# A change to a kernel

A Trainium2 kernel in Tile. Each change is traced through the code before it is run; then its result is given, and at the end why.

## The inputs

From the reference program:

~~~python
D_MODEL = 1024
BATCH = 1
SEQ = 256
DEPTH = 2
D_MLSTM = D_MODEL
N_MLSTM_HEADS = 4
MLSTM_HEAD_DIM = D_MLSTM // N_MLSTM_HEADS
D_CONV = D_MODEL
N_CONV_GROUPS = 8
D_MIX = D_MLSTM + D_CONV
D_IN_PROJ = 2 * D_MLSTM + 2 * D_CONV
MLSTM_CONV_K = 4
CONFORMER_CONV_K = 31
CHUNK = 128
D_FF = 4 * D_MODEL
N_ADA = 6
EPS = 1e-6
DEPTH_2 = 1
MEM_LEN = 256
RMS_EPS = 1e-6
NEG_INF = -1e30
FORCE = 1e6
POOL_WINDOWS = (2, 4, 8, 16)
POOL_GROUPS = len(POOL_WINDOWS)
POOL_GROUP_DIM = D_MODEL // 8
POOL_WIDTH = POOL_GROUPS * POOL_GROUP_DIM
NSA_HEADS = 16
NSA_KV_HEADS = 4
NSA_GROUP = NSA_HEADS // NSA_KV_HEADS
HEAD_DIM = 64
NSA_WIDTH = NSA_HEADS * HEAD_DIM
KV_WIDTH = NSA_KV_HEADS * HEAD_DIM
CMP_LEN = 32
CMP_STRIDE = 16
SEL_BLOCK = 64
N_SELECT = 16
WINDOW = 512
NSA_Q_BLOCK = 64
X_HEADS = 4
X_HEAD_DIM = 128
X_WIDTH = X_HEADS * X_HEAD_DIM
N_BUCKETS = 32
MAX_DISTANCE = 128
PEER_HEADS = 8
N_KEYS = 128
N_EXPERTS = N_KEYS * N_KEYS
PEER_QDIM = 256
PEER_HALF = PEER_QDIM // 2
def setup_inputs(seed=0):
    out = dict(first_inputs(seed))
    for name, value in second_inputs(seed + 1).items():
        if name != "x":
            out[name + "_2"] = value
    return out
def setup_inputs(seed=0):
    import zlib
    import numpy as np
    out = dict(_drawn_inputs(seed))
    spreads = {}
    factors = {'b_conv_m': 5.224,
     'g_mh': 3.716,
     'b_dw': 3.966,
     'g_cn': 2.967,
     'b_cn': 8.0,
     'pe_k_2': 64.0,
     'g_mem_2': 8.0,
     'g_ffn_2': 5.874,
     'rel_bias_2': 3.061,
     'pool_scale_2': 3.895}
    for name, (base, spread) in spreads.items():
        noise = np.random.default_rng([zlib.crc32(name.encode()), seed]).standard_normal(out[name].shape)
        drawn = base * np.exp(spread * noise) if base else spread * noise
        out[name] = __import__('jax').numpy.asarray(drawn.astype(out[name].dtype))
    for name, factor in factors.items():
        out[name] = (out[name] * factor).astype(out[name].dtype)
    return out
~~~

## The kernel

This version passes the check below. Parts that the changes do not touch are left out, as marked.

~~~python
import math
from contextlib import ExitStack
import concourse.bass as bass
import concourse.tile as tile
from concourse import mybir
from concourse._compat import with_exitstack
F32 = mybir.dt.float32
F32R = mybir.dt.float32r
U32 = mybir.dt.uint32
AF = mybir.ActivationFunctionType
OP = mybir.AluOpType
PSUM = bass.MemoryType.PSUM
P = 128
T = 256
D = 1024
KC = 8
L1 = 2
N_B = 101
STORE = 56
EPS = 1e-6
COLS = {}
NCOL = 0
# ... lines 23 to 31 left out
CONST = {}
NCONST = 0
# ... lines 34 to 36 left out
class Stream:
    RAW, HI, LO = 4, 4, 3
    def __init__(self, nc, pool):
        self.nc, self.pool = nc, pool
        self.units = []
        self.n_dma = self.n_hi = self.n_lo = self.n_use = 0
        self.raw, self.hi, self.lo = {}, {}, {}
        self.sub = nc.vector
    def add(self, ap):
        self.units.append(ap)
    def pump(self):
        nc, n = self.nc, len(self.units)
        while True:
            moved = False
            while self.n_dma < n and self.n_dma < self.n_lo + self.RAW:
                t = self.pool.tile([P, KC, P], F32, name="wraw", tag="wraw", bufs=self.RAW)
# ... lines 53 to 57 left out
            if i < self.n_dma and i < self.n_use + self.HI:
                self.hi[i] = self.pool.tile([P, KC, P], F32R, name="whi", tag="whi", bufs=self.HI)
# ... lines 60 to 63 left out
            if i < self.n_hi and i < self.n_use + self.LO:
                self.lo[i] = self.pool.tile([P, KC, P], F32R, name="wlo", tag="wlo", bufs=self.LO)
                self.sub.tensor_tensor(out=self.lo[i], in0=self.raw.pop(i), in1=self.hi[i].bitcast(F32),
                                       op=OP.subtract)
                self.n_lo += 1
                moved = True
            if not moved:
                break
    def next(self):
        self.pump()
        i = self.n_use
        assert i < self.n_lo
        self.n_use += 1
        return self.hi.pop(i), self.lo.pop(i)
@with_exitstack
def build(ctx: ExitStack, tc: tile.TileContext, A, out, stop=None):
    nc = tc.nc
    ctx.enter_context(tc.manual_schedule())
    const = ctx.enter_context(tc.tile_pool(name="const", bufs=1))
    wp = ctx.enter_context(tc.tile_pool(name="wp", bufs=1))
    act = ctx.enter_context(tc.tile_pool(name="act", bufs=11))
    sm = ctx.enter_context(tc.tile_pool(name="sm", bufs=2))
    ps = ctx.enter_context(tc.tile_pool(name="ps", bufs=1, space=PSUM))
    dram = ctx.enter_context(tc.tile_pool(name="dram", bufs=1, space=bass.MemoryType.DRAM))
    b1_stack = ExitStack()
    b1 = b1_stack.enter_context(tc.tile_pool(name="b1", bufs=1))
    def big(name, shape=(P, KC, T), dt=F32):
        return act.tile(list(shape), dt, name=name, tag="act")
    def small(name, n=T, bufs=2):
        return sm.tile([P, n], F32, name=name, tag=name, bufs=bufs)
    def mm_bank():
        return ps.tile([P, 512], F32, name="mm", tag="mm", bufs=2)
    def aux_bank():
        return ps.tile([P, 512], F32, name="aux", tag="aux", bufs=2)
    def acc_bank():
        return ps.tile([P, 512], F32, name="acc", tag="acc", bufs=4)
    mm = nc.tensor.matmul
    sc = nc.scalar
    ve = nc.vector
    cols = const.tile([P, NCOL], F32, name="cols")
    nc.sync.dma_start(cols, A["cols"])
    def col(name, l=None, i=0, n=1):
        o, w = COLS[(name, l)] if l is not None else COLS[name]
        return cols[:, o + i:o + i + n]
    x = const.tile([P, KC, T], F32, name="x")
    nc.sync.dma_start(x, A["xT"])
    cst = const.tile([P, NCONST], F32, name="cst")
    nc.sync.dma_start(cst, A["cst"])
    def cc(name, i=0, n=None):
        o, w = CONST[name]
        return cst[:, o + i:o + i + (n or w)]
    ident = cc("ident")
    eps = const.tile([P, 1], F32, name="eps")
    nc.gpsimd.memset(eps, EPS)
    ones = {}
    for d in (1, 128, 256):
        ones[d] = const.tile([P, P], F32, name=f"ones{d}")
        nc.gpsimd.memset(ones[d], 1.0 / d)
    table = [None]
    def tab(name):
        if table[0] != name:
            sc.preload_act_table_set(name)
            table[0] = name
    LNEXP, SILU, EXP = "natural_log_exp_and_others", "silu_and_others", "exp_and_others"
    pending = []
    def flush():
        while pending:
            pending.pop(0)()
    def split_chunk(src, hi, lo):
        sc.copy(hi, src)
        pending.append(lambda: ve.tensor_tensor(out=lo, in0=src, in1=hi.bitcast(F32), op=OP.subtract))
    later = []
    def run_later():
        while later:
            later.pop(0)()
    bgq, fillq = [], []
    def step(q, n):
        while n > 0 and q:
            try:
                next(q[0])
                n -= 1
            except StopIteration:
                q.pop(0)
    def bg(n):
        step(bgq, n)
    def fill(n):
        step(fillq, n)
    def finish(g):
        for _ in g:
            pass
    ws = Stream(nc, wp)
    def three(o, hi, lo, rhs, start, stop):
        xh, xl = rhs
        mm(o, hi, xh, start=start, stop=False)
        mm(o, hi, xl, start=False, stop=False)
        mm(o, lo, xh, start=False, stop=stop)
    def unit(rhs, o, start, stop):
        flush()
        hi, lo = ws.next()
        for k in range(KC):
            three(o, hi[:, k, :], lo[:, k, :], rhs[k], start and k == 0, stop and k == KC - 1)
            if k == 3:
                run_later()
    def unit_pair(rhs, outs):
        flush()
        w = [ws.next() for _ in outs]
        for k in range(KC):
            for o, (hi, lo) in zip(outs, w):
                three(o, hi[:, k, :], lo[:, k, :], rhs[k], k == 0, k == KC - 1)
            if k == 3:
                run_later()
    def pairs(hi, lo):
        return [(hi[:, k, :], lo[:, k, :]) for k in range(KC)]
    def sum_acc(o, sq, k):
        mm(o[:, :T], ones[1], sq, start=k == 0, stop=k == KC - 1)
    def rstd_of(o):
        r = small("rs_r")
        tab(LNEXP)
        sc.activation(r, o[:, :T], AF.Ln, bias=eps, scale=1.0 / D)
        sc.activation(r, r, AF.Exp, scale=-0.5)
        return r
    def sumsq(src):
        o = aux_bank()
        for k in range(KC):
            q = small("sq", bufs=2)
            sc.activation(q, src[:, k, :], AF.Square)
            sum_acc(o, q, k)
        return o
    def modulated(src, o, scale, shift):
        r = rstd_of(o)
        hi, lo = big("h_h", dt=F32R), big("h_l", dt=F32R)
        for k in range(KC):
            t = small("ta", bufs=3)
            ve.tensor_tensor(out=t, in0=src[:, k, :], in1=r, op=OP.mult)
            h = small("tb", bufs=3)
            sc.activation(h, t, AF.Identity, bias=0.0 if shift is None else shift[:, k:k + 1],
                          scale=scale[:, k:k + 1])
            flush()
            split_chunk(h, hi[:, k, :], lo[:, k, :])
        fill(2)
        return pairs(hi, lo)
    def premod(l, g, isc):
        s = b1.tile([P, KC], F32, name="premod", tag="premod", bufs=2)
        ve.scalar_tensor_tensor(out=s, in0=mods[l][:, isc * 8:isc * 8 + 8], scalar=1.0, in1=col(g, l, n=8),
                                op0=OP.add, op1=OP.mult)
        return s
    def gated(l, g, igt):
        s = b1.tile([P, KC], F32, name="gated", tag="gated", bufs=2)
        ve.tensor_tensor(out=s, in0=mods[l][:, igt * 8:igt * 8 + 8], in1=col(g, l, n=8), op=OP.mult)
        return s
    def evict_y(o, y, k, gcol, so):
        q = small("sq", bufs=2)
        sc.activation(q, o, AF.Square)
        sc.activation(y[:, k, :], o, AF.Identity, scale=gcol[:, k:k + 1])
        sum_acc(so, q, k)
    def residual(y, so):
        r = rstd_of(so)
        fill(2)
        o = aux_bank()
        for k in range(KC):
            t = small("ta", bufs=3)
            ve.tensor_tensor(out=t, in0=y[:, k, :], in1=r, op=OP.mult)
            ve.tensor_tensor(out=x[:, k, :], in0=x[:, k, :], in1=t, op=OP.add)
            q = small("sq", bufs=2)
            sc.activation(q, x[:, k, :], AF.Square)
            sum_acc(o, q, k)
            if k % 2:
                fill(1)
        return o
    tab(SILU)
    csil = const.tile([P, KC], F32, name="csil")
    sc.activation(csil, col("c", n=8), AF.Silu)
    crep = const.tile([P, KC, 32], F32, name="crep")
    ve.tensor_copy(crep, csil[:, :, None].to_broadcast([P, KC, 32]))
    mods = [const.tile([P, 48], F32, name=f"mod{l}") for l in range(L1)]
    def ada(l, third, bank, ahead, eng):
        wt = {}
        def load(kc):
            if kc < KC:
                wt[kc] = big("wada", (P, 4, 512))
                eng.dma_start(wt[kc], A["w_ada"][l, kc * P:(kc + 1) * P, third * 2048:(third + 1) * 2048])
        for kc in range(ahead):
            load(kc)
        yield
        o = bank()
        for kc in range(KC):
            w = wt.pop(kc)
            for g in range(4):
                mm(o[32 * g:32 * g + 32, :], crep[:, kc, :], w[:, g, :], start=kc == 0, stop=kc == KC - 1,
                   tile_position=(0, 32 * g))
            load(kc + ahead)
            yield
        row = b1.tile([P, 512], F32, name="wide", tag="wide", bufs=3)
        sc.copy(row, o)
        yield
        tr = bank()
        for b in range(4):
            nc.tensor.transpose(tr[:, b * P:(b + 1) * P], row[:, b * P:(b + 1) * P], ident)
        m = mods[l][:, third * 16:(third + 1) * 16]
        src = tr.rearrange("p (b g r) -> p g b r", b=4, g=4)[:, :, :, 0]
        ve.tensor_tensor(out=m.rearrange("p (g b) -> p g b", b=4), in0=src,
                         in1=col("b_ada", l, third * 16, 16).rearrange("p (g b) -> p g b", b=4), op=OP.add)
        yield
    rvd = dram.tile([16, 384], F32, name="rvd")
    def bias_rows():
        relx = b1.tile([33, 16], F32, name="relx")
        nc.gpsimd.memset(relx[32:33, :], -1e30)
        nc.sync.dma_start(relx[0:32, :], A["rel"])
        oh = b1.tile([P, 512], F32, name="wide", tag="wide", bufs=3)[0:33, 0:384]
        nc.sync.dma_start(oh, A["buckets"])
        o = aux_bank()
        mm(o[0:16, 0:384], relx, oh, start=True, stop=True)
        rv = b1.tile([P, 512], F32, name="wide", tag="wide", bufs=3)[0:16, 0:384]
        ve.tensor_copy(rv, o[0:16, 0:384])
        nc.gpsimd.dma_start(rvd, rv)
    memo = {}
    def memory_prep():
        mt = big("mem")
        nc.gpsimd.dma_start(mt, A["memT"])
        o = sumsq(mt)
        r = rstd_of(o)
        hi, lo = big("mem_h", dt=F32R), big("mem_l", dt=F32R)
        for k in range(KC):
            t = small("tb", bufs=3)
            ve.scalar_tensor_tensor(out=t, in0=mt[:, k, :], scalar=col("g_mem_2", i=k), in1=r, op0=OP.mult, op1=OP.mult)
            split_chunk(t, hi[:, k, :], lo[:, k, :])
            flush()
        memo["h"] = pairs(hi, lo)
        memo["kv"] = big("mkv", (P, 2, 4, T))
    def memory_keys():
        for c in range(4):
            o = mm_bank()
            hi, lo = ws.next()
            for k in range(KC):
                three(o[:, :T], hi[:, k, :], lo[:, k, :], memo["h"][k], k == 0, k == KC - 1)
                if k % 2:
                    yield
            sc.copy(memo["kv"][:, 0, c, :], o[:, :T])
    def memory_values():
        outs = [mm_bank(), mm_bank()]
        for _ in token_major(memo["h"], outs, 4, 512):
            yield
        for s in range(2):
            sc.copy(memo["kv"][:, 1, 2 * s:2 * s + 2, :].rearrange("p a b -> p (a b)"), outs[s])
    def token_major(rhs, outs, n_units, n):
        per = 1024 // n
        for u in range(n_units):
# ... lines 311 to 313 left out
            for s in range(2):
                for i in range(per):
# ... lines 316 to 322 left out
                    if n == 512 or i % 2:
                        yield
    if stop is None or stop < 2:
        for l in range(L1 if stop is None else stop + 1):
            for u in range(54):
                ws.add(A["wA"][l, u])
            if l == 1 and stop is None:
                for u in range(4):
                    ws.add(A["wB"][u])
            for u in range(54, 118):
                ws.add(A["wA"][l, u])
    if stop is None or stop >= 2:
        for u in range(4 if stop is None else 0, N_B):
            ws.add(A["wB"][u])
        for j in range(STORE):
# ... lines 338 to 342 left out
    cvd = [dram.tile([D, 288], F32, name=f"cvd{l}") for l in range(L1)]
    def layer(l, xo):
        h = modulated(x, xo, premod(l, "g_pre_mix", 1), mods[l][:, 0:8])
        tab(SILU)
        wg = b1.tile([P, 24, 32], F32, name="wg", tag="wg", bufs=1)
# ... lines 348 to 354 left out
        def conv_load(c):
            if c >= KC:
                return
            r = b1.tile([P, 4, 284], F32, name="cwin", tag="cwin", bufs=2)
# ... lines 359 to 363 left out
            t = b1.tile([P, 32, 32], F32, name="ctap", tag="ctap", bufs=2)
# ... lines 365 to 367 left out
        def conv31(c):
            o = aux_bank()
            r, t = win.pop(c)
            for k in range(8):
                for g in range(4):
                    mm(o[32 * g:32 * g + 32, 0:T], t[:, g * 8 + k, :], r[:, g, 4 * k:4 * k + T], start=k == 0,
                       stop=k == 7, tile_position=(0, 32 * g))
                if k % 2:
                    yield
            conv_load(c + 2)
            sc.activation(cv[:, c, :], o[:, 0:T], AF.Identity, bias=col("b_dw", l, c), scale=0.5)
        def conv_norm(c2):
# ... lines 380 to 383 left out
            sq = b1.tile([P, 512], F32, name="wide", tag="wide", bufs=3)
# ... lines 385 to 387 left out
            s2 = b1.tile([P, 512], F32, name="wide", tag="wide", bufs=3)
# ... lines 389 to 393 left out
        for c in range(KC):
# ... lines 395 to 404 left out
            ap = b1.tile([P, 288], F32, name="apad", tag="apad", bufs=2)
# ... lines 406 to 415 left out
        def conv4(c):
            t = small("ta", bufs=3)
            xm = xms.pop(c)
            ve.tensor_scalar(t, xm[:, 0:T], col("w_conv_m", l, c * 4), col("b_conv_m", l, c), op0=OP.mult,
                             op1=OP.add)
            for k in range(1, 4):
                ve.scalar_tensor_tensor(out=t, in0=xm[:, k:k + T], scalar=col("w_conv_m", l, c * 4 + k), in1=t,
                                        op0=OP.mult, op1=OP.add)
            xc = small("tb", bufs=3)
            sc.activation(xc, t, AF.Silu)
            split_chunk(xc, xch[:, c, :], xcl[:, c, :])
        for c in range(KC):
            o = mm_bank()
            unit(h, o[:, :T], True, True)
            xm = xms[c] = b1.tile([P, 3 + T], F32, name="xm", tag="xm", bufs=3)
# ... lines 431 to 437 left out
        hg = b1.tile([P, KC], F32, name="hg", tag="hg", bufs=2)
# ... lines 439 to 455 left out
        vsum = b1.tile([P, 2, 4], F32, name="vsum", tag="vsum", bufs=1)
        for hp in range(2):
# ... lines 458 to 473 left out
        def transpose_v(c2):
            o = aux_bank()
            for j in range(2):
                c = 2 * c2 + j
                for s in range(2):
                    nc.tensor.transpose(o[:, j * T + s * P:j * T + (s + 1) * P],
                                        v[:, s, c // 2, (c % 2) * P:(c % 2 + 1) * P], ident)
            ve.tensor_copy(vT[:, 2 * c2:2 * c2 + 2, :].rearrange("p a b -> p (a b)"), o)
# ... lines 482 to 515 left out
        sc.activation(ft, ft, AF.Exp, scale=-1.0)
        sc.activation(ft, ft, AF.Ln, bias=1.0)
# ... lines 518 to 520 left out
        def scores(hd):
            so = acc_bank()
            ss.append(so)
            for k in range(2):
                kc = hd * 2 + k
                mm(so[:, 0:T], kk[:, kc, 0:P], q[:, kc, :], start=k == 0, stop=k == 1)
            for k in range(2):
                kc = hd * 2 + k
                mm(so[:, T:384], kk[:, kc, P:], q[:, kc, P:], start=k == 0, stop=k == 1)
# ... lines 530 to 540 left out
        negm = b1.tile([P, 512], F32, name="wide", tag="wide", bufs=3)[:, 0:384]
        ve.tensor_scalar(negm[:, 0:T], mx, -1.0, None, op0=OP.mult)
        ve.tensor_scalar(negm[:, T:], mx[:, P:], -1.0, None, op0=OP.mult)
        rc = b1.tile([P, 2, 4], F32, name="rc", tag="rc", bufs=1)
        ve.tensor_copy(rc, rT[:, 0:T].rearrange("p (s h r) -> p s h r", s=2, h=4)[:, :, :, 0])
        ve.tensor_tensor(out=emt, in0=bcum, in1=mx, op=OP.add)
        nv = b1.tile([P, 2, 4], F32, name="nv", tag="nv", bufs=1)
# ... lines 548 to 550 left out
        def weights(hd):
            wb = mm_bank()
            mm(wb[:, 0:384], cc("sel_b", hd * P, P), negm, start=True, stop=True)
            w = b1.tile([P, 384], F32, name="mw", tag="mw", bufs=2)
            tab(LNEXP)
            sc.activation(w[:, 0:T], wb[:, 0:T], AF.Exp, bias=rc[:, 0, hd:hd + 1])
            sc.activation(w[:, T:], wb[:, T:384], AF.Exp, bias=rc[:, 1, hd:hd + 1])
            for o in (0, T):
                nc.gpsimd.affine_select(w[:, o:o + P], w[:, o:o + P], pattern=[[1, P]], compare_op=OP.is_ge,
                                        fill=0.0, base=0, channel_multiplier=-1)
            wts.append(w)
        weights(0)
        sc.activation(emt, emt, AF.Exp, scale=-1.0)
        den = aux_bank()
        nsb = big("nsb")
        for hd in range(4):
            for s in range(2):
                ve.tensor_scalar(v[:, s, hd, :], v[:, s, hd, :], nv[:, s, hd:hd + 1], None, op0=OP.add)
            sw = b1.tile([P, 384], F32, name="msw", tag="msw", bufs=2)
            ve.scalar_tensor_tensor(out=sw, in0=ss[hd][:, 0:384], scalar=1.0 / 16, in1=wts[hd], op0=OP.mult,
                                    op1=OP.mult)
            if hd < 3:
                weights(hd + 1)
            bg(1)
            no = acc_bank()
            for e in range(2):
                mm(no[:, e * T:(e + 1) * T], v[:, 0, hd, e * P:(e + 1) * P], sw[:, 0:T], start=True, stop=False)
# ... lines 578 to 582 left out
            sq = b1.tile([P, 512], F32, name="wide", tag="wide", bufs=3)
            sc.activation(sq, no, AF.Square)
            ve.tensor_tensor(out=nsb[:, 2 * hd:2 * hd + 2, :], in0=no.rearrange("p (a b) -> p a b", a=2),
                             in1=sz[:, 2 * hd:2 * hd + 2, :], op=OP.mult)
            for e in range(2):
                mm(den[32 * hd:32 * hd + 32, T:], ones[256][:, 0:32], sq[:, e * T:(e + 1) * T], start=e == 0,
                   stop=e == 1, tile_position=(0, 32 * hd))
        dd, vv = rows[:, 0, :], rows[:, 1, :]
        sc.activation(dd, den[:, 0:T], AF.Abs)
        ve.tensor_tensor(out=dd, in0=dd, in1=emt, op=OP.max)
        ve.scalar_tensor_tensor(out=dd, in0=dd, scalar=EPS, in1=dd, op0=OP.mult, op1=OP.mult)
        ve.tensor_tensor(out=vv, in0=den[:, T:], in1=dd, op=OP.add)
# ... lines 595 to 597 left out
        sc.activation(vv, vv, AF.Exp, scale=-0.5)
        bg(4)
        hmh, hml = big("hm_h", dt=F32R), big("hm_l", dt=F32R)
        for hd in range(4):
            o = acc_bank()
            mm(o[:, 0:T], cc("sel_b", hd * P, P), vv, start=True, stop=True)
            for e in range(2):
                c = hd * 2 + e
                ve.tensor_tensor(out=nsb[:, c, :], in0=nsb[:, c, :], in1=o[:, 0:T], op=OP.mult)
                flush()
                split_chunk(nsb[:, c, :], hmh[:, c, :], hml[:, c, :])
            bg(1)
        bg(10000)
        ah, al = big("a_h", dt=F32R), big("a_l", dt=F32R)
        hm = pairs(hmh, hml)
        accs = [acc_bank() for _ in range(4)]
        yo = [accs[m // 2][:, (m % 2) * T:(m % 2 + 1) * T] for m in range(KC)]
        tab(SILU)
        for m in range(KC):
            unit(hm, yo[m], m % 2 == 0, False)
            sc.activation(cv[:, m, :], cv[:, m, :], AF.Silu, bias=col("b_cn", l, m), scale=col("g_cn", l, m))
            split_chunk(cv[:, m, :], ah[:, m, :], al[:, m, :])
        if l == 0:
            fillq.append(ada(1, 0, mm_bank, 4, nc.gpsimd))
            fill(1)
        elif stop is None:
            memory_prep()
            fillq.append(memory_keys())
        gc = gated(l, "g_post_mix", 2)
        y = big("y")
        so = aux_bank()
        for m in range(KC):
            unit(pairs(ah, al), yo[m], False, m % 2 == 1)
            if m % 2:
                evict_y(yo[m - 1], y, m - 1, gc, so)
                evict_y(yo[m], y, m, gc, so)
        xo = residual(y, so)
        h = modulated(x, xo, premod(l, "g_pre_mlp", 4), mods[l][:, 24:32])
        fill(1000)
        accs = [acc_bank() for _ in range(4)]
        yo = [accs[m // 2][:, (m % 2) * T:(m % 2 + 1) * T] for m in range(KC)]
        gc = gated(l, "g_post_mlp", 5)
        so = None
        fs = []
        def square(c, o, fh, fl):
            r = small("ta", bufs=3)
            sc.activation(r, o, AF.Relu)
            f = small("tb", bufs=3)
            sc.activation(f, r, AF.Square)
            split_chunk(f, fh[:, c, :], fl[:, c, :])
        for kg in range(4):
            fh, fl = big("f_h", dt=F32R), big("f_l", dt=F32R)
            for c in range(KC):
                if kg == 0 and c < 2:
                    if c == 0:
                        o2 = [mm_bank()[:, :T] for _ in range(2)]
# ... lines 654 to 659 left out
            if kg == 3:
                y = big("y")
                so = aux_bank()
                if l == 0:
                    fillq.append(ada(1, 1, mm_bank, 4, nc.gpsimd))
                    fill(1)
                elif stop is None:
                    fillq.append(memory_values())
            for m in range(KC):
                unit(pairs(fh, fl), yo[m], kg == 0 and m % 2 == 0, kg == 3 and m % 2 == 1)
                if kg == 3 and m % 2:
                    evict_y(yo[m - 1], y, m - 1, gc, so)
                    evict_y(yo[m], y, m, gc, so)
        return residual(y, so)
    bias_rows()
    if stop is None or stop < 2:
        finish(ada(0, 0, mm_bank, 8, nc.sync))
        xo = sumsq(x)
        for l in range(L1):
            xo = layer(l, xo)
# ... lines 680 to 682 left out
    else:
        xo = sumsq(x)
    b1_stack.close()
    if stop is not None and stop < 2:
        nc.sync.dma_start(out, x)
        return
    if stop is not None:
        memory_prep()
        finish(memory_keys())
        finish(memory_values())
    wk_stack = ctx.enter_context(ExitStack())
    wk = wk_stack.enter_context(tc.tile_pool(name="wk", bufs=1))
    wcmp = big("wcmp", (P, 2, 16, 64))
    nc.sync.dma_start(wcmp, A["wcmp"])
    pe = wk.tile([P, 2, 16], F32, name="pe")
    nc.sync.dma_start(pe, A["pe"])
    wgrp = wk.tile([P, 4, P], F32, name="wgrp")
# ... lines 700 to 702 left out
    for g2 in range(2):
        tz = big("tz", (P, KC, T))
        nc.sync.dma_start(tz, bass.AP(tensor=src.tensor, offset=src.offset + g2 * 8 * 384,
                                      ap=[[1, P], [384, 8], [1, T]]))
        tzs.append(tz)
    kcz = wk.tile([P, 4, 32], F32, name="kcz")
    nc.gpsimd.memset(kcz, 0.0)
    vcx = wk.tile([P, 2, 4, 32], F32, name="vcx")
    nc.gpsimd.memset(vcx, 0.0)
    vcr = wk.tile([P, 4, 4, 64], F32, name="vcr")
    nc.gpsimd.memset(vcr, 0.0)
    tcm = wk.tile([P, 2, 16, 32], F32, name="tcm")
    nc.gpsimd.memset(tcm, -1e30)
    up = wk.tile([P, 16 + T], F32, name="up")
# ... lines 717 to 722 left out
    def tokens(i, outs):
        tok = wk.tile([P, 4, T], F32, name="tok", tag="st", bufs=2)
# ... lines 725 to 729 left out
        blk = wk.tile([P, 16, 4, 15], F32, name="blk", tag="pt", bufs=2)
# ... lines 731 to 735 left out
    def compress(i, blk):
        o = aux_bank()
        for l in range(16):
            for hf in range(2):
# ... lines 740 to 748 left out
    def spread_vc():
        tr = aux_bank()
        for gp in range(2):
            nc.tensor.transpose(tr[:, gp * P:(gp + 1) * P], vcx[:, gp].rearrange("p a b -> p (a b)"), ident)
        for r in range(4):
            b = slice(32 * r, 32 * r + 32)
            ve.tensor_copy(vcr[b, r].rearrange("p a b -> p (a b)"), tr[b, 0:T])
# ... lines 756 to 763 left out
    bgs = wk.tile([P, 2, 3, 16], F32, name="bgs")
# ... lines 765 to 768 left out
    def spread_gates():
        tr = aux_bank()
        for t in range(2):
            nc.tensor.transpose(tr[:, t * P:(t + 1) * P], bgT[:, t * P:(t + 1) * P], ident)
        ve.tensor_scalar(bgs.rearrange("p t b h -> p t (b h)"),
                         tr[:, 0:T].rearrange("p (t n) -> p t n", t=2)[:, :, 0:48], 1.0, 0.5, op0=OP.add,
                         op1=OP.mult)
        ve.tensor_scalar(bgs[:, 0, 0, :], bgs[:, 0, 0, :], cc("has"), None, op0=OP.mult)
# ... lines 777 to 790 left out
    pct = wk.tile([P, 4, T], F32, name="pct")
    def cmp_steps(g):
# ... lines 793 to 803 left out
        p = wk.tile([P, 2, 4, 32], F32, name="pc", tag="pc", bufs=2)
# ... lines 805 to 807 left out
        m = wk.tile([P, 2, 4], F32, name="cm", tag="cm", bufs=2)
# ... lines 809 to 823 left out
    def cmp_all():
        gens = [cmp_steps(g) for g in range(4)]
        for n in range(7):
            for g in range(3, -1, -1):
                if 0 <= n - g < 4:
                    next(gens[g])
            yield
# ... lines 831 to 846 left out
    def cross():
# ... lines 848 to 851 left out
        def c1(t, h2):
            if h2 == 0:
                ps_[t] = (wk.tile([P, 4, T], F32, name="xp", tag="st", bufs=2),
                          wk.tile([P, 4], F32, name="xm4", tag="xm4", bufs=2),
                          wk.tile([P, 4], F32, name="xf4", tag="xf4", bufs=2))
# ... lines 857 to 868 left out
        def c2(t):
            p, m, f = ps_[t]
            ve.reciprocal(f, f)
            for hd in range(4):
                ve.tensor_scalar(p[:, hd, :], p[:, hd, :], f[:, hd:hd + 1], None, op0=OP.mult)
        def c3(t, h2):
            p = ps_[t][0]
            tr = aux_bank()
            for j in range(2):
                for mb in range(2):
                    nc.tensor.transpose(tr[:, (j * 2 + mb) * P:(j * 2 + mb + 1) * P],
                                        p[:, 2 * h2 + j, mb * P:(mb + 1) * P], ident)
            sc.copy(pt[:, 2 * h2:2 * h2 + 2, :, t * P:(t + 1) * P].rearrange("p a b t -> p (a b) t"),
                    tr.rearrange("p (a t) -> p a t", a=4))
        def c4(hd):
            o = aux_bank()
            for mb in range(2):
                vv = mkv[:, 1].rearrange("p a b -> p (a b)")[:, mb * 512 + hd * P:mb * 512 + (hd + 1) * P]
                mm(o[:, 0:T], vv, pt[:, hd, mb, :], start=mb == 0, stop=mb == 1)
            split_chunk(o[:, 0:T], xo2[0][:, 0, hd, :], xo2[0][:, 1, hd, :])
# ... lines 889 to 909 left out
    vt = wk.tile([P, 2, 2, T], F32, name="vt")
    for br in range(2):
# ... lines 912 to 915 left out
        for s in range(2):
            sc.copy(vt[:, br, s, :], vo[s][:, :T])
        bg(2)
    def att_scores(u):
        g, tch, rp = u
        gp = g // 2
        ns = T if tch else P
        st = wk.tile([P, 2, 2, ns], F32, name="st", tag="st", bufs=2)
        for i in range(2):
            hd = g * 4 + rp * 2 + i
            o = acc_bank()
            rhs = kz[:, g, :].rearrange("p (b s) -> p b s", b=2)[:, :, 0:ns]
            mm(o[:, 0:2 * ns], q[:, gp * 4 + rp * 2 + i, tch * P:(tch + 1) * P], rhs, start=True, stop=True)
            tz = tzs[hd // 8][:, hd % 8, ns - 1::-1]
            ve.tensor_tensor(out=st[:, i], in0=o[:, 0:2 * ns].rearrange("p (b s) -> p b s", b=2),
                             in1=tz[:, None, :].to_broadcast([P, 2, ns]), op=OP.add)
        s4 = st.rearrange("p i b s -> p (i b) s")
        m = wk.tile([P, 2, 2], F32, name="sm4", tag="sm4", bufs=3)
        m4 = m.rearrange("p i b -> p (i b)")
        ve.tensor_reduce(m4, s4, axis=mybir.AxisListType.X, op=OP.max, negate=True)
        f = wk.tile([P, 2, 2], F32, name="sf4", tag="sf4", bufs=3)
        f4 = f.rearrange("p i b -> p (i b)")
        for n in range(4):
            sc.activation(s4[:, n, :], s4[:, n, :], AF.Exp, bias=m4[:, n:n + 1], accum_out=f4[:, n:n + 1])
        return st, f
    def att_scale(u, st, f):
        g, tch, rp = u
        s4 = st.rearrange("p i b s -> p (i b) s")
        f4 = f.rearrange("p i b -> p (i b)")
        ve.reciprocal(f4, f4)
        hd = g * 4 + rp * 2
        ve.tensor_tensor(out=f, in0=f, in1=bgs[:, tch, 1:3, hd:hd + 2].rearrange("p b h -> p h b"), op=OP.mult)
        for n in range(4):
            ve.tensor_scalar(s4[:, n, :], s4[:, n, :], f4[:, n:n + 1], None, op0=OP.mult)
    def att_transpose(u, st):
        g, tch, rp = u
        nb = 2 if tch else 1
        pt = wk.tile([P, 2 * nb, 2, P], F32, name="pt", tag="pt", bufs=2)
        for b2 in range(nb):
            tr = aux_bank()
            for j in range(2):
                br, sb = (b2, j) if nb == 2 else (j, 0)
                for i in range(2):
                    nc.tensor.transpose(tr[:, (j * 2 + i) * P:(j * 2 + i + 1) * P], st[:, i, br, sb * P:(sb + 1) * P],
                                        ident)
            sc.copy(pt[:, 2 * b2:2 * b2 + 2].rearrange("p a i t -> p (a i t)"), tr)
        return pt
    onhl = []
    def att_values(u, pt):
        g, tch, rp = u
        nb = 2 if tch else 1
        gp, hf = g // 2, g % 2
        r = slice(64 * hf, 64 * hf + 64)
        o = aux_bank()
        for n in range(2 * nb):
            br, sb = (n // 2, n % 2) if nb == 2 else (n, 0)
            mm(o[r, 0:T], vt[:, br, sb, g * 64:(g + 1) * 64], pt[:, n].rearrange("p i t -> p (i t)"), start=n == 0,
               stop=False, tile_position=(0, 64 * hf))
        for i in range(2):
            mm(o[r, i * P:(i + 1) * P], vcr[:, rp * 2 + i, g, :], pct[:, g, tch * P:(tch + 1) * P], start=False,
               stop=i == 1, tile_position=(0, 64 * hf))
        c = gp * 4 + rp * 2
        o2 = o[r, 0:T].rearrange("p (i t) -> p i t", i=2)
        split_chunk(o2, onhl[0][r, c:c + 2, tch * P:(tch + 1) * P], onhl[1][r, c:c + 2, tch * P:(tch + 1) * P])
    def attention():
        onhl.extend((big("on_h", dt=F32R), big("on_l", dt=F32R)))
        us = [(g, tch, rp) for g in range(4) for rp in range(2) for tch in (1, 0)]
        n = len(us)
        sts, pts = {}, {}
        for i in range(n + 2):
            if 0 <= i - 1 < n:
                att_scale(us[i - 1], *sts[i - 1])
            if i < n:
                sts[i] = att_scores(us[i])
            yield
            if 0 <= i - 1 < n:
                pts[i - 1] = att_transpose(us[i - 1], sts.pop(i - 1)[0])
            if 0 <= i - 2 < n:
                att_values(us[i - 2], pts.pop(i - 2))
            yield
    pl2 = big("pl_hl", (P, 2, 4, T), F32R)
    plh, pll = pl2[:, 0], pl2[:, 1]
    def pool_mix(g, pl):
        o = mm_bank()
        mm(o[:, :T], wgrp[:, g, :], pl, start=True, stop=True)
        t = small("tb", bufs=3)
        sc.activation(t, o[:, :T], AF.Copy, scale=col("pool_scale_2", i=g))
        split_chunk(t, plh[:, g, :], pll[:, g, :])
    for g in range(4):
# ... lines 1005 to 1009 left out
        d = 1
        while d < w:
            b = small("pa", 16 + T, bufs=2)
            ve.tensor_tensor(out=b[:, d:], in0=a[:, d:], in1=a[:, 0:16 + T - d], op=OP.add)
            nc.gpsimd.memset(b[:, 0:d], 0.0)
            a = b
            d *= 2
        pl = small("ta", bufs=3)
        ve.scalar_tensor_tensor(out=pl, in0=a[:, 16:], scalar=1.0 / w, in1=up[:, 16:], op0=OP.mult,
                                op1=OP.subtract)
        ve.tensor_tensor(out=pl[:, 0:16], in0=a[:, 16:32], in1=cc("rcnt", g * 16, 16), op=OP.mult)
        ve.tensor_tensor(out=pl[:, 0:16], in0=pl[:, 0:16], in1=up[:, 16:32], op=OP.subtract)
        later.append(lambda g=g, pl=pl: pool_mix(g, pl))
        bg(2)
    bg(1000)
    bgq.append(attention())
    mg = big("mg")
    def merge(br, c, y):
        o = mm_bank()
        unit(h, o[:, :T], True, True)
        sg = small("sg")
        sc.activation(sg, o[:, :T], AF.Tanh, scale=0.5)
        bg(1)
        o = mm_bank()
        flush()
        y(o[:, :T], c)
        if br == 0:
            ve.scalar_tensor_tensor(out=mg[:, c, :], in0=sg, scalar=1.0, in1=o[:, :T], op0=OP.add, op1=OP.mult)
        else:
            t = small("ta", bufs=3)
            ve.scalar_tensor_tensor(out=t, in0=sg, scalar=1.0, in1=o[:, :T], op0=OP.add, op1=OP.mult)
            ve.tensor_tensor(out=mg[:, c, :], in0=mg[:, c, :], in1=t, op=OP.add)
    half = {}
    def y_half(rh, rl, key):
        def f(o, c):
            if c % 2 == 0:
                half[key] = ws.next()
            hi, lo = half[key]
            for k in range(4):
                n = (c % 2) * 4 + k
                three(o, hi[:, n, :], lo[:, n, :], (rh[:, k, :], rl[:, k, :]), k == 0, k == 3)
        return f
# ... lines 1052 to 1064 left out
    def project(c, o):
        ve.scalar_tensor_tensor(out=x[:, c, :], in0=o[:, :T], scalar=0.5, in1=x[:, c, :], op0=OP.mult, op1=OP.add)
        sq = small("sq", bufs=2)
        sc.activation(sq, x[:, c, :], AF.Square)
        later.append(lambda: sum_acc(xo, sq, c))
# ... lines 1070 to 1084 left out
    pp = ctx.enter_context(tc.tile_pool(name="pp", bufs=1))
    h = modulated(x, xo, col("g_ffn_2", n=8), None)
    sk = big("sk", (P, 16, P))
    nc.sync.dma_start(sk, A["sk"])
    iota = pp.tile([P, P], F32, name="iota")
    nc.gpsimd.iota(iota, pattern=[[1, P]], base=0, channel_multiplier=0, allow_small_or_imprecise_dtypes=True)
    sv = pp.tile([P, 2, 16, 16], F32, name="sv")
    iu = pp.tile([P, 2, 16, 16], U32, name="iu")
    icol, jcol, gcol = [pp.tile([P, T], F32, name=n) for n in ("icol", "jcol", "gcol")]
    def top16(src, val, idx):
        w = pp.tile([P, T], F32, name="tk", tag="tk", bufs=2)[:, 0:src.shape[-1]]
        ve.max(val[:, 0:8], src)
        ve.max_index(idx[:, 0:8], val[:, 0:8], src)
        ve.match_replace(w, val[:, 0:8], src, -3e38)
        ve.max(val[:, 8:16], w)
        ve.max_index(idx[:, 8:16], val[:, 8:16], w)
    def keys(grp, t, bank):
        for i in range(4):
            hp = grp * 4 + i
            top16(bank[:, i * P:(i + 1) * P], sv[:, t, hp, :], iu[:, t, hp, :])
            yield
    def route(t):
        X = mybir.AxisListType.X
        fi = pp.tile([P, 16, 16], F32, name="fi", tag="fi", bufs=1)
        ve.tensor_copy(fi, iu[:, t])
        cand = pp.tile([P, 8, 16, 16], F32, name="cand", tag="st8", bufs=2)
        s2 = sv[:, t].rearrange("p (h s) k -> p h s k", s=2)
        f2 = fi.rearrange("p (h s) k -> p h s k", s=2)
        ve.tensor_tensor(out=cand, in0=s2[:, :, 0, :, None].to_broadcast([P, 8, 16, 16]),
                         in1=s2[:, :, 1, None, :].to_broadcast([P, 8, 16, 16]), op=OP.add)
        best = pp.tile([P, 8, 16], F32, name="best", tag="best", bufs=1)
        pos = pp.tile([P, 2, 8, 16], U32, name="pos", tag="pos", bufs=1)
        yield
        for hd in range(8):
            top16(cand[:, hd].rearrange("p a b -> p (a b)"), best[:, hd, :], pos[:, 0, hd, :])
            yield
        ve.tensor_scalar(pos[:, 1], pos[:, 0], 15, None, op0=OP.bitwise_and)
        ve.tensor_scalar(pos[:, 0], pos[:, 0], 4, None, op0=OP.logical_shift_right)
        pf = pp.tile([P, 2, 8, 16], F32, name="pf", tag="pf", bufs=1)
        ve.tensor_copy(pf, pos)
        top = pp.tile([P, 8], F32, name="top", tag="top", bufs=1)
        ve.tensor_copy(top, best[:, :, 0])
        ve.tensor_tensor(out=best, in0=best, in1=top[:, :, None].to_broadcast([P, 8, 16]), op=OP.subtract)
        sc.activation(best, best, AF.Exp)
        sm8 = pp.tile([P, 8], F32, name="sm8", tag="sm8", bufs=1)
        ve.tensor_reduce(sm8, best, axis=X, op=OP.add)
        ve.reciprocal(sm8, sm8)
        ve.tensor_tensor(out=best, in0=best, in1=sm8[:, :, None].to_broadcast([P, 8, 16]), op=OP.mult)
        yield
        dst = [best.rearrange("p h k -> p (h k)")]
        for s in range(2):
            eq = pp.tile([P, 8, 16, 16], F32, name="eq", tag="st8", bufs=2)
            ve.tensor_tensor(out=eq.rearrange("p h k a -> p (h k) a"),
                             in0=pf[:, s].rearrange("p h k -> p (h k)")[:, :, None].to_broadcast([P, P, 16]),
                             in1=iota[:, None, 0:16].to_broadcast([P, P, 16]), op=OP.is_equal)
            yield
            ve.tensor_tensor(out=eq, in0=eq, in1=f2[:, :, s, None, :].to_broadcast([P, 8, 16, 16]), op=OP.mult)
            yield
            ids = pf[:, s].rearrange("p h k -> p (h k)")
            ve.tensor_reduce(ids, eq.rearrange("p h k a -> p (h k) a"), axis=X, op=OP.add)
            dst.append(ids)
            yield
        tr = aux_bank()
        for n, d in enumerate(dst):
            nc.tensor.transpose(tr[:, n * P:(n + 1) * P], d, ident)
        for n, d in enumerate((gcol, icol, jcol)):
            ve.tensor_copy(d[:, t * P:(t + 1) * P], tr[:, n * P:(n + 1) * P])
        yield
    NB = 4
    NBG = 2
    wd = dram.tile([16, P, P * 16], F32, name="wd")
    def onehots(b):
        oa = pp.tile([P, NB, P], F32, name="oa", tag="oa", bufs=2)
        ob = pp.tile([P, NB, P], F32, name="ob", tag="ob", bufs=2)
        for i in range(NB):
            t = b * NB + i
            ve.tensor_scalar(oa[:, i, :], iota, icol[:, t:t + 1], None, op0=OP.is_equal)
            ve.tensor_scalar(ob[:, i, :], iota, jcol[:, t:t + 1], gcol[:, t:t + 1], op0=OP.is_equal, op1=OP.mult)
        return oa, ob
    def weights():
        nxt = onehots(0)
        stg = None
        for b in range(T // NB):
            oa, ob = nxt
            if b + 1 < T // NB:
                nxt = onehots(b + 1)
            o = aux_bank()
            for i in range(NB):
                mm(o[:, i * P:(i + 1) * P], oa[:, i, :], ob[:, i, :], start=True, stop=True)
            if b % 4 == 0:
                stg = pp.tile([P, P, 16], F32, name="stg", tag="st8", bufs=2)
            sc.copy(stg[:, :, (b % 4) * NB:(b % 4 + 1) * NB], o.rearrange("p (t j) -> p j t", t=NB))
            if b % 4 == 3:
                sc.dma_start(wd[b // 4, :, :], stg.rearrange("p j t -> p (j t)"))
            yield
    ws.sub = nc.gpsimd
    gens = []
    for grp in range(4):
        while len(gens) > 2 and not all(g.gi_frame is None for g in gens[:-2]):
            bg(1)
        banks = [acc_bank(), acc_bank()]
        for i in range(4):
            hp = grp * 4 + i
            o = mm_bank()
            unit(h, o[:, :T], True, True)
            qc = small("ta", bufs=3)
            sc.copy(qc, o[:, :T])
            for t in range(2):
                mm(banks[t][:, i * P:(i + 1) * P], qc[:, t * P:(t + 1) * P], sk[:, hp, :], start=True, stop=True)
            bg(2)
        for t in range(2):
            g = keys(grp, t, banks[t])
            gens.append(g)
            bgq.append(g)
    for t in range(2):
        bgq.append(route(t))
    bgq.append(weights())
    store = [big(f"store{i}") for i in range(STORE // 8)]
    def slot(j):
        j %= STORE
        return store[j // 8][:, j % 8, :]
    def u_unit(j):
        o = mm_bank()
        unit(h, o[:, :T], True, True)
        return o
    for j in range(STORE):
        o = u_unit(j)
        sc.activation(slot(j), o[:, :T], AF.Gelu)
        bg(NBG)
    bg(10000)
    ws.sub = nc.vector
    wts = {}
    def load_w(jb):
        w = big("wt", (P, 16, 8, 16))
        nc.sync.dma_start(w.rearrange("p g j t -> p g (j t)"),
                          wd[:, :, jb * 128:(jb + 1) * 128].rearrange("g p n -> p g n"))
        wts[jb] = w
    def weighted(j):
        if j % 8 == 0:
            if j == 0:
                load_w(0)
            if j // 8 + 1 < 16:
                load_w(j // 8 + 1)
        w = wts[j // 8][:, :, j % 8, :]
        g = small("ta", bufs=3)
        ve.tensor_tensor(out=g.rearrange("p (a b) -> p a b", a=16), in0=slot(j).rearrange("p (a b) -> p a b", a=16),
                         in1=w, op=OP.mult)
        return g
    def split(g):
        gh = pp.tile([P, T], F32R, name="gh", tag="gh", bufs=2)
        gl = pp.tile([P, T], F32R, name="gl", tag="gl", bufs=2)
        split_chunk(g, gh, gl)
        flush()
        return gh, gl
    accs = [acc_bank() for _ in range(4)]
    yo = [accs[m // 2][:, (m % 2) * T:(m % 2 + 1) * T] for m in range(KC)]
    nxt = split(weighted(0))
    for j in range(P):
# ... lines 1243 to 1247 left out
        hi, lo = ws.next()
        if g is not None:
            nxt = split(g)
        for c in range(KC):
            mm(yo[c], hi[:, c, :], gh, start=j == 0 and c % 2 == 0, stop=False)
            mm(yo[c], lo[:, c, :], gh, start=False, stop=False)
            mm(yo[c], hi[:, c, :], gl, start=False, stop=j == P - 1 and c % 2 == 1)
    xo = aux_bank()
    for c in range(KC):
        ve.tensor_tensor(out=x[:, c, :], in0=x[:, c, :], in1=yo[c], op=OP.add)
        sq = small("sq", bufs=2)
# ... lines 1259 to 1266 left out
def layout(inp):
    import numpy as np
    f = {k: np.asarray(v) for k, v in inp.items()}
    def colmat(v, w):
        return v.reshape(w, P).T
    def actT(v):
        return v.reshape(T, KC, P).transpose(2, 1, 0)
    cols = np.zeros((P, NCOL), np.float32)
    def put(name, l, a):
        o, w = COLS[(name, l)] if l is not None else COLS[name]
        cols[:, o:o + w] = a
# ... lines 1278 to 1293 left out
    def putc(name, a):
        o, w = CONST[name]
        cst[:, o:o + w] = a
# ... lines 1297 to 1303 left out
    def tiles(w):
        K, M = w.shape
        return w.reshape(K // P, P, M // P, P).transpose(2, 1, 0, 3)
# ... lines 1307 to 1331 left out
    def kvc(i):
        return w2[:, o_kv + 256 * i:o_kv + 256 * (i + 1)]
    def rows(w, n):
        return w.reshape(w.shape[0] * n // 1024 // P, 1024 // n, P, n).transpose(0, 2, 1, 3).reshape(-1, P, KC, P)
    def halves(w):
        t = tiles(w)
        return t.reshape(4, 2, P, 4, P).transpose(0, 2, 1, 3, 4).reshape(4, P, KC, P)
# ... lines 1339 to 1374 left out
def kernel(**inputs):
# ... lines 1376 to 1380 left out
    aps = {n: nc.dram_tensor(n, a.shape, mybir.dt.from_np(a.dtype), kind="ExternalInput").ap()
           for n, a in arrays.items()}
    out = nc.dram_tensor("out", (P, KC, T), F32, kind="ExternalOutput").ap()
# ... lines 1384 to 1388 left out
~~~

## The check

Each version is built for the chip and then run in the instruction-level simulator with its race detector on. The run must end, and the outputs must be finite and agree with the reference within bounds. A version can fail by a data race, a semaphore race, a deadlock, NaN or inf, wrong values, a read of memory that it has not written, or a refusal by the build. The simulator fills memory that was never written with NaN and refuses most reads of bytes that still belong to an earlier tile. Tile gives a tile its slot at its first write; tiles of one tag take their slots in the order in which the code first writes them, while other ready work may be reordered; a deadlock over slots is found when the kernel is built.

## Change 1, to the kernel above

~~~diff
--- before.py
+++ after.py
@@ -215,8 +215,9 @@
         q = small("sq", bufs=2)
         sc.activation(q, o, AF.Square)
         sc.activation(y[:, k, :], o, AF.Identity, scale=gcol[:, k:k + 1])
-        sum_acc(so, q, k)
+        later.append(lambda: sum_acc(so, q, k))
     def residual(y, so):
+        run_later()
         r = rstd_of(so)
         fill(2)
         o = aux_bank()
@@ -280,16 +281,28 @@
     def memory_prep():
         mt = big("mem")
         nc.gpsimd.dma_start(mt, A["memT"])
-        o = sumsq(mt)
+        yield
+        o = aux_bank()
+        for k in range(KC):
+            q = small("sq", bufs=2)
+            sc.activation(q, mt[:, k, :], AF.Square)
+            later.append(lambda q=q, k=k: sum_acc(o, q, k))
+            if k % 2:
+                yield
+        run_later()
         r = rstd_of(o)
         hi, lo = big("mem_h", dt=F32R), big("mem_l", dt=F32R)
+        yield
         for k in range(KC):
             t = small("tb", bufs=3)
             ve.scalar_tensor_tensor(out=t, in0=mt[:, k, :], scalar=col("g_mem_2", i=k), in1=r, op0=OP.mult, op1=OP.mult)
+            flush()
             split_chunk(t, hi[:, k, :], lo[:, k, :])
-            flush()
+            if k % 2:
+                yield
         memo["h"] = pairs(hi, lo)
         memo["kv"] = big("mkv", (P, 2, 4, T))
+        yield
     def memory_keys():
         for c in range(4):
             o = mm_bank()
@@ -613,24 +626,28 @@
         accs = [acc_bank() for _ in range(4)]
         yo = [accs[m // 2][:, (m % 2) * T:(m % 2 + 1) * T] for m in range(KC)]
         tab(SILU)
+        if l == 1 and stop is None:
+            bgq.append(memory_prep())
         for m in range(KC):
             unit(hm, yo[m], m % 2 == 0, False)
             sc.activation(cv[:, m, :], cv[:, m, :], AF.Silu, bias=col("b_cn", l, m), scale=col("g_cn", l, m))
             split_chunk(cv[:, m, :], ah[:, m, :], al[:, m, :])
+            bg(1)
         if l == 0:
             fillq.append(ada(1, 0, mm_bank, 4, nc.gpsimd))
             fill(1)
         elif stop is None:
-            memory_prep()
             fillq.append(memory_keys())
         gc = gated(l, "g_post_mix", 2)
         y = big("y")
         so = aux_bank()
         for m in range(KC):
             unit(pairs(ah, al), yo[m], False, m % 2 == 1)
+            bg(1)
             if m % 2:
                 evict_y(yo[m - 1], y, m - 1, gc, so)
                 evict_y(yo[m], y, m, gc, so)
+        bg(1000)
         xo = residual(y, so)
         h = modulated(x, xo, premod(l, "g_pre_mlp", 4), mods[l][:, 24:32])
         fill(1000)
@@ -687,7 +704,8 @@
         nc.sync.dma_start(out, x)
         return
     if stop is not None:
-        memory_prep()
+        finish(memory_prep())
+        flush()
         finish(memory_keys())
         finish(memory_values())
     wk_stack = ctx.enter_context(ExitStack())
@@ -966,7 +984,7 @@
         nb = 2 if tch else 1
         gp, hf = g // 2, g % 2
         r = slice(64 * hf, 64 * hf + 64)
-        o = aux_bank()
+        o = acc_bank()
         for n in range(2 * nb):
             br, sb = (n // 2, n % 2) if nb == 2 else (n, 0)
             mm(o[r, 0:T], vt[:, br, sb, g * 64:(g + 1) * 64], pt[:, n].rearrange("p i t -> p (i t)"), start=n == 0,
@@ -988,10 +1006,10 @@
             if i < n:
                 sts[i] = att_scores(us[i])
             yield
+            if 0 <= i - 2 < n:
+                att_values(us[i - 2], pts.pop(i - 2))
             if 0 <= i - 1 < n:
                 pts[i - 1] = att_transpose(us[i - 1], sts.pop(i - 1)[0])
-            if 0 <= i - 2 < n:
-                att_values(us[i - 2], pts.pop(i - 2))
             yield
     pl2 = big("pl_hl", (P, 2, 4, T), F32R)
     plh, pll = pl2[:, 0], pl2[:, 1]
@@ -1180,7 +1198,7 @@
     ws.sub = nc.gpsimd
     gens = []
     for grp in range(4):
-        while len(gens) > 2 and not all(g.gi_frame is None for g in gens[:-2]):
+        while any(g.gi_frame is not None for g in gens[:max(0, 2 * grp - 2)]):
             bg(1)
         banks = [acc_bank(), acc_bank()]
         for i in range(4):
@@ -1189,16 +1207,18 @@
             unit(h, o[:, :T], True, True)
             qc = small("ta", bufs=3)
             sc.copy(qc, o[:, :T])
+            def score(i=i, hp=hp, qc=qc, banks=banks):
+                for t in range(2):
+                    mm(banks[t][:, i * P:(i + 1) * P], qc[:, t * P:(t + 1) * P], sk[:, hp, :], start=True, stop=True)
+            later.append(score)
+            bg(2)
+        def select(grp=grp, banks=banks):
             for t in range(2):
-                mm(banks[t][:, i * P:(i + 1) * P], qc[:, t * P:(t + 1) * P], sk[:, hp, :], start=True, stop=True)
-            bg(2)
-        for t in range(2):
-            g = keys(grp, t, banks[t])
-            gens.append(g)
-            bgq.append(g)
-    for t in range(2):
-        bgq.append(route(t))
-    bgq.append(weights())
+                g = keys(grp, t, banks[t])
+                gens.append(g)
+                bgq.append(g)
+        later.append(select)
+    later.append(lambda: bgq.extend([route(0), route(1), weights()]))
     store = [big(f"store{i}") for i in range(STORE // 8)]
     def slot(j):
         j %= STORE
~~~

### Trace

1. The diff, hunk by hunk.
 - `evict_y`: the `so` matmul moves into `later`; `residual` begins with `run_later()`. Touches tag `sq` (2 slots) and the aux bank `so`.
 - `memory_prep` becomes a generator. Its square sums go through `later`, and `flush()` now precedes `split_chunk`. Tags `act`, `sq`, `tb`, `rs_r`, one aux bank.
 - `layer`: for l == 1 `memory_prep` sits in `bgq`, with `bg(1)` in both unit loops and `bg(1000)` before `residual`.
 - The `stop` branch is wrapped in `finish` plus `flush`.
 - `att_values` takes `acc_bank` (4 slots) instead of aux (2), and runs before `att_transpose`.
 - PEER: `score`, `select` and the extension of `bgq` go through `later`; the wait loop counts `gens[:max(0, 2*grp-2)]`.

2. `evict_y` closures. `lambda: sum_acc(so, q, k)` has no defaults. Does it bind late? `q`, `k` and `so` are locals of one `evict_y` call, so each call owns its cells. k = 0..7 run in append order, hence `start` at 0 and `stop` at 7 keep their places.

3. `sq` slots. Could a third Square wait on a matmul not yet emitted? At m = 1 two entries (k = 0, 1) are queued. Unit m = 2 emits them at its own k == 3, before the evictions at m = 3. After m = 7, entries 6 and 7 are emitted by `run_later()` as the first line of `residual`, ahead of `rstd_of(so)` and of the next `sq`. The kg == 3 loop has the same rhythm and ends in `residual`. Never more than two are outstanding.

4. `memory_prep` steps by hand. The yields are: 1 after the DMA; 2 to 5 after k = 1, 3, 5, 7; 6 after rstd; 7 to 10 after the pairs of the second loop; 11 last. The earlier `bg(10000)` emptied `bgq`. First unit loop: m = 0 gives the DMA, m = 1 gives squares 0 and 1, m = 2 gives 2 and 3, m = 4 gives 6 and 7. Each pair is consumed by the next unit's `run_later`, so `sq` holds two. At m = 5 the unit emits matmul 7 and the generator then reads `o`. At m = 6 and 7 chunks 0..3 are made. Second loop: m = 0 gives 4 and 5, m = 1 gives 6 and 7, m = 2 sets `memo`. The memory squares end before the first `evict_y`, so the two users of `sq` never overlap. `lambda q=q, k=k` binds the loop variables, and `o` is never rebound there.

5. Is `lo[:, 7, :]` of the memory written before `memory_keys` reads it? `memory_keys` has no flush. The subtract for chunk 7 is pending after m = 1 of the second loop, and `flush()` at the start of unit m = 2 emits it. `fill(2)` in `residual` comes after `bg(1000)`, so `memo["h"]` and `memo["kv"]` exist. No `fill` is called between the append of `memory_keys` and that point.

6. Pending order in the second memory loop: `flush()` before the split leaves one `tb` tile unread by its subtract while the next is written; with 3 slots that is enough. The flush also emits the pending `al` subtract, only earlier, still ahead of `unit(pairs(ah, al), ...)`.

7. `act` slots. At the DMA into `mem` the visible live tiles are `cv`, `hmh`, `hml`, `ah`; adding `al`, `mem`, `mem_h`, `mem_l` makes 8 of 11. In the second loop: `ah`, `al`, `mem`, `mem_h`, `mem_l`, `y`, then `mkv`. No first write waits on a later reader. `rs_r` holds only the memory's r until m = 1 and has two slots. For aux, the memory sum is read at m = 5 of the first loop, and `so` is first written in unit m = 2 of the second.

8. Activation tables. `tab(LNEXP)` now falls at m = 5, and the Silu of m = 6 follows with no `tab(SILU)`. Is the result garbage? The Trainium skill's ScalarE page warns that a function missing from the active set gives a wrong result without a fault, and says a back-end pass places a load before every activation that needs one. The passing code already leans on this: `AF.Gelu` in the store loop alternates with `AF.Exp` from `route`, with no `tab` between. The cost is extra loads, not values.

9. Matmuls inserted inside a unit's accumulation. `run_later` at k == 3 writes `so`, or the score banks, while `yo[m]` or an mm bank is open. The Trainium skill's PSUM page says a first matmul clears the bits of its own 2 KiB bank only; these are separate tiles in separate banks. Safe.

10. Attention. Iteration i: scores(i) take two acc tiles, yield; values(i-2) take one acc tile, transpose(i-1) takes up to two aux tiles. `pts[i-2]` was made one iteration earlier; at i = 2 it is `pts[0]`, at i = 17 it is `pts[15]`. `pt` has 2 slots and its older tile is read before the newer is written. Does a pending subtract hold an acc slot too long? Within the merge loops, the outer `bg(1)` that runs the values is followed by the `flush()` at the head of the next `unit`, so there one value tile plus two score tiles need at most 3 of 4. Aux pressure falls. The half-bank rows `r` written are exactly those read through `o2`, and `start=n == 0` still opens the group. Any acc holder in the partly left out lines around `merge` cannot be checked; the printed `merge` uses mm banks.

11. PEER waits. grp 0 and 1: empty slice. During grp 1's first unit, `later` runs score(3) of grp 0 and then `select`, so `gens` gets two entries; four `bg(2)` give the 8 yields. At grp 2 the slice `gens[:2]` drives both to exhaustion, where `gi_frame` becomes None, before grp 2's banks are written in its second unit. At grp 3 `gens` holds four entries, from groups 0 and 1, and `gens[:4]` covers them. Group 2's `select` has not run, and its two banks plus group 3's two make 4. Does the while loop end? `step` pops on StopIteration without counting, so the last generator is retired.

12. PEER bindings and slots. `score` binds `i, hp, qc, banks` and `select` binds `banks`. `qc` has 3 `ta` slots and at most two tiles live. After grp 3, score(3), `select` and the extend run in order inside the first `u_unit`, so routes follow all keys. `sk` is last read there, before the first `store` write; `hi`, `lo`, `sk` and 7 stores are 10 of 11 anyway. `bg(10000)` ends the queue before `load_w`.

13. The `stop` branch finishes the generator and flushes before the keys; it closes. Weighing: no fault was reached. The riskiest new access is the read of the memory's `lo` chunk 7 by `memory_keys`, closed by `flush()` at the head of the units m = 2 onward. Residual doubt lies in acc use by unseen lines and in the table switch. Forecast: it passes.

Verdict before the run: it passes the check (chance of passing: 87 in 100).

### Result

The version passed the check.

## Why change 1 passed

A near version read memory that it had not written, or went out of bounds:

~~~text
RuntimeError: Attempt to read data for psum tensor acc1204_14428 (id: 484) accessed memory that's potentially conflicting with
  - acc945_13357 (line 100, id: 444)
~~~

From that version to this one:

~~~diff
--- before.py
+++ after.py
@@ -97,6 +97,5 @@
         return ps.tile([P, 512], F32, name="aux", tag="aux", bufs=2)
     def acc_bank():
-        import sys
-        return ps.tile([P, 512], F32, name=f"acc{sys._getframe(1).f_lineno}", tag="acc", bufs=4)
+        return ps.tile([P, 512], F32, name="acc", tag="acc", bufs=4)
     mm = nc.tensor.matmul
     sc = nc.scalar
@@ -1209,5 +1208,5 @@
             qc = small("ta", bufs=3)
             sc.copy(qc, o[:, :T])
-            def score(i=i, hp=hp, qc=qc):
+            def score(i=i, hp=hp, qc=qc, banks=banks):
                 for t in range(2):
                     mm(banks[t][:, i * P:(i + 1) * P], qc[:, t * P:(t + 1) * P], sk[:, hp, :], start=True, stop=True)
~~~

The place that could most easily break is the last score of each group. `score` is queued in `later` and runs at `k == 3` of the next `unit`. For `i` = 0, 1, 2 that is a unit of the same group. For `i` = 3 of groups 0 to 2 it is the first unit of the next group, after `banks = [acc_bank(), acc_bank()]` has rebound the name. The default in `def score(i=i, hp=hp, qc=qc, banks=banks)` keeps the matmul on the group's own banks, the ones that `select(grp=grp, banks=banks)` gives to `keys`.

The near version lacks only that default, apart from the tile naming. There, group 0's fourth score goes to group 1's banks, so columns 384 to 511 of group 0's banks stay unwritten, and `top16(bank[:, i * P:(i + 1) * P], ...)` reads them at `i` = 3. The message fits: a read of `acc1204_14428` meets bytes of the older `acc945_13357`. The first is likely a PEER bank and the second likely an attention score bank in the same slot.

The deciding rule is Python's late binding of closure names, seen in the code. The message shows the checker's rule on bytes of an earlier tile. Queue order does the rest: score 3, then `select`, run in that order, and `gens[:max(0, 2 * grp - 2)]` retires the generators of the group two back before its slots are rewritten.

The trace in hindsight. The forecast was right. Steps 11 and 12 decided it: step 11 places score(3) of group 0 in group 1's first unit, and step 12 says "`score` binds `i, hp, qc, banks`". Step 12 does not say what an unbound `banks` would do, and the last step named the memory's `lo` chunk 7 as the riskiest access instead.

The recount holds: 11 yields, 8 key yields per group, 4 acc banks at groups 2 and 3, 10 of 11 `act` slots.

Step 10 left unseen acc holders open, and step 8 leaned on a load placed by the back end. The pass settles the first for the checker; it settles nothing about table loads on a chip (not run).

To carry over. When matmuls in a loop are deferred through a queue that drains after the loop rebinds its PSUM tiles, check that every closure binds the tiles by default argument or holds them as locals of one call. Trace the last item of each group, whose call runs in the next group.
